# A change to a kernel

A Trainium2 kernel in raw Bass. Each change is traced through the code before it is run; then its result is given, and at the end why.

## The inputs

From the reference program:

~~~python
D_MODEL = 1024
BATCH = 1
SEQ = 256
DEPTH = 2
CTX_LEN = 256
GRID_W = 64
MLA_HEADS = 4
QK_NOPE = 64
QK_ROPE = 32
V_DIM = 64
Q_LORA = 256
KV_LORA = 128
ATTN_W = MLA_HEADS * V_DIM
Q_BLOCK = 128
ROPE_BASE = 10000.0
AXIS_DIM = QK_ROPE // 2
AXIS_FREQS = AXIS_DIM // 2
CONV_W = 256
CONV_K = 31
FOURIER_W = 256
FOURIER_GROUPS = 4
FOURIER_GDIM = FOURIER_W // FOURIER_GROUPS
SGU_W = 256
SGU_GROUPS = 4
SGU_GDIM = SGU_W // SGU_GROUPS
CHUNK = 128
MIX_W = ATTN_W + CONV_W + FOURIER_W + SGU_W
Q_OFF = 0
KV_OFF = Q_OFF + Q_LORA
ROPE_OFF = KV_OFF + KV_LORA
CONV_OFF = ROPE_OFF + QK_ROPE
FOUR_OFF = CONV_OFF + 2 * CONV_W
SGU_OFF = FOUR_OFF + FOURIER_W
GATE_OFF = SGU_OFF + 2 * SGU_W
IN_DIM = GATE_OFF + MIX_W
RMS_EPS = 1e-6
LN_EPS = 1e-5
N_MIX_HEADS = 16
HEAD_DIM = D_MODEL // N_MIX_HEADS
N_HEADS_DIL = 6
DILATED_PAIRS = ((128, 1), (512, 4), (2048, 16))
N_HEADS_DIFF = 4
DIFF_QK_DIM = HEAD_DIM // 2
N_HEADS_SB = 6
D_IN = sum(IN_SIZES)
D_FF = 2816
NORM_EPS = 1e-6
def setup_inputs(seed=0):
    out = dict(first_inputs(seed))
    for name, value in second_inputs(seed + 1).items():
        if name != "x":
            out[name + "_2"] = value
    return out
def setup_inputs(seed=0):
    import zlib
    import numpy as np
    out = dict(_drawn_inputs(seed))
    spreads = {}
    factors = {'ctx': 4.5,
     'b_ada': 3.865,
     'norm_g': 5.325,
     'q_norm_g': 8.0,
     'kv_norm_g': 8.0,
     'conv_b': 8.0,
     'conv_ln_g': 8.0,
     'conv_ln_b': 35.131,
     'b_pw': 25.939,
     'b_fourier': 23.341,
     'sgu_ln_g': 8.0,
     'sgu_ln_b': 8.0,
     'diff_subln_gain_2': 14.577}
    for name, (base, spread) in spreads.items():
        noise = np.random.default_rng([zlib.crc32(name.encode()), seed]).standard_normal(out[name].shape)
        drawn = base * np.exp(spread * noise) if base else spread * noise
        out[name] = __import__('jax').numpy.asarray(drawn.astype(out[name].dtype))
    for name, factor in factors.items():
        out[name] = (out[name] * factor).astype(out[name].dtype)
    return out
~~~

## The kernel

This version passes the check below. Parts that the changes do not touch are left out, as marked.

~~~python
from contextlib import ExitStack
import numpy as np
import concourse.bass as bass
from concourse import mybir
F32 = mybir.dt.float32
F32R = mybir.dt.float32r
ACT = mybir.ActivationFunctionType
ALU = mybir.AluOpType
AXX = mybir.AxisListType.X
P = 128
D = 1024
KD = D // P
T = 256
# ... lines 14 to 24 left out
FG_DIM = 64
ADA_SLOTS = 12
WIN_SLOTS = [(416, 256), (672, 256), (0, 256), (256, 160), (928, 256), (1184, 256), (1440, 256),
# ... lines 28 to 34 stand in the diff
FFN_CHUNKS = FF // P
FFN_SLOTS = 3 * FFN_PAIRS
# ... lines 37 to 42 stand in the diff
        self.sems, self.counts = {}, {}
    def sem(self, stage):
        if stage not in self.sems:
            self.sems[stage] = self.ctx.enter_context(self.nc.semaphore(stage))
        return self.sems[stage]
    def done(self, stage, *key):
        s = self.sem(stage)
        self.counts[stage] = self.counts.get(stage, 0) + 1
        self.table[(stage,) + key] = self.counts[stage]
        return s, 1
    def at(self, stage, *key):
        return self.sem(stage), self.table.get((stage,) + key, 1)
def constants():
# ... lines 56 to 58 left out
    ident = np.eye(P, dtype=f)
# ... lines 60 to 63 left out
    scale = 1.0 / np.sqrt(T * FG_DIM)
# ... lines 65 to 70 left out
    rows = T // 64
# ... lines 72 to 76 left out
    for d in range(ROPE):
        ax, half, fr = d // 16, (d % 16) // 8, d % 8
# ... lines 79 to 111 left out
PB = projection_banks()
# ... lines 113 to 120 left out
YB = [{(t, h): 2 * t + h for t in range(4) for h in range(2)}, {(t, h): 4 + 2 * t + h for t in range(2) for h in range(2)}]
# ... lines 122 to 125 left out
for s, (_, kind, blocks) in enumerate(MIX_SLOTS):
# ... lines 127 to 132 left out
for _, kind, blocks, _ in PROJ2_AHEAD + PROJ2_STEPS:
    PB2.setdefault((kind, blocks[0]), 6 + len(PB2) % 2)
QKSC = [0.125] * 3 + [1.0] * 3 + [32 ** -0.5] * 2 + [1.0] * 2 + [0.125] * 3 + [1.0] * 3
SB_GROUPS = (range(0, 4), range(4, N_SB))
SB_OUT = (2, 3, 0)
UNIT_HEAD = list(range(N_DIL)) + [h for d in range(N_DIFF) for h in (None, N_DIL + d)]
def program(nc, I, out, table):
    ctx = ExitStack()
    with ctx:
        def sb(name, shape, scope=ctx, dt=F32):
            return scope.enter_context(nc.sbuf_tensor(name, shape, dt))
        M = Marks(nc, ctx, table)
        done, at = M.done, M.at
# ... lines 146 to 150 left out
        X = sb("residual", [P, 2, D])
        KB = sb("const_base", [P, C_END])
        vec = sb("vectors", [P, 3, P])
        vT = sb("vectors_T", [P, 3, P])
        ada = sb("ada", [P, 2, 24, 2])
        adag = sb("ada_gain", [P, KD, 2])
        stat = sb("stat", [P, 64])
# ... lines 158 to 160 left out
        pre_row = ytmp[:, :, :].rearrange("p a b -> p (a b)")
        lam_in = sb("lambda_in", [P, 2, 128])
        lamv = sb("lambda", [P, 2, 8])
        first = ctx.enter_context(ExitStack())
# ... lines 165 to 196 left out
        CG = carve(4 * SEGP).rearrange("p (j s n) -> p j s n", j=2, s=2)
# ... lines 198 to 201 left out
        U = carve(1024).rearrange("p (j n) -> p j n", j=2)
# ... lines 203 to 211 left out
        XN2 = sb("x_scaled_2", [P, 2, D])
        HX = sb("input_split", [P, KD, 2, T], dt=F32R)
        HH, HL = HX[:, :, 0, :], HX[:, :, 1, :]
        HBH = sb("hidden_high", [P, 2, T], dt=F32R)
        HBL = sb("hidden_low", [P, 2, T], dt=F32R)
        hbuf = sb("hidden", [P, 2, T])
        sgate = sb("silu_gate", [P, 2, T])
        gsum = sb("gate_sum", [P, 2, T])
# ... lines 220 to 231 left out
        ident, ones = KB[:, C_ID:C_ID + P], KB[:, C_ONES:C_ONES + P]
# ... lines 233 to 239 left out
        B = [ctx.enter_context(nc.psum_tensor(f"bank{i}", [P, 512], F32)) for i in range(8)]
        slot_loaded = [M.sem(f"slot{i}_loaded") for i in range(RING)]
        s_silu, s_h, s_hh, s_hl = (M.sem(n) for n in ("silu_ready", "hidden_ready", "hidden_high_ready", "hidden_low_ready"))
        s_gate, s_up = M.sem("gate_sum_ready"), M.sem("up_sum_ready")
        s_high, s_low, s_used = (M.sem(n) for n in ("unit_high_ready", "unit_low_ready", "unit_used"))
# ... lines 245 to 280 left out
        for kind, n in SITES:
            if kind == "ffn":
                add(("ffn", n), [None] * FFN_SLOTS)
            else:
                w = I["w_in_2"][n]
                two_part.update(len(SLOTS) + s for s, ((b0, b1), _, _) in enumerate(MIX_SLOTS) if b1 != b0 + 1)
                add(("win2", n), [colslot(w, P * b0, 256) if b1 == b0 + 1 else ((colslot(w, P * b0, P)[0], colslot(w, P * b1, P)[0]), P) for (b0, b1), _, _ in MIX_SLOTS])
                add(("wout2", n), [rows2(I["w_out_2"][n], s) for s in range(4)])
        UNITS2, unit_base = [], []
        for kind, n in SITES:
            unit_base.append(len(UNITS2))
            if kind == "ffn":
# ... lines 293 to 299 stand in the diff
        unit_base.append(len(UNITS2))
        last_unit = {m: U for U, (m, _, _) in enumerate(UNITS2)}
# ... lines 302 to 316 left out
        def rows(n):
            return slot(n).rearrange("p (r n) -> p r n", r=2)
        def step(v, j, per):
            return v if j is None else j * per + v
        def y_out(i, t, hf):
            return (s_used, unit_base[i + 1]) if (t, hf) == (1, 1) else at("y_ready", "site", i, t, hf)
        def unit_source(U):
            n, half, kind = UNITS2[U]
# ... lines 325 to 352 left out
        def _(sp):
            def fill(n, src, w):
                if n - RING in last_unit:
                    sp.wait_ge(s_low, last_unit[n - RING] + 1)
                elif n >= RING:
                    sp.wait_ge(*at(*LAST[n - RING]))
                if n in two_part:
                    for q in range(2):
                        sp.dma_start(cols(n)[:, :, q * P:(q + 1) * P], src[q]).then_inc(slot_loaded[n % RING], 16)
                    return
                dst = cols(n, w) if w else rows(n)
                sp.dma_start(dst, src).then_inc(slot_loaded[n % RING], 16)
            sp.dma_start(vec[:, 0, :], I["k_vec1"][0]).then_inc(M.sem("vec_loaded"), 16)
            sp.dma_start(vec[:, 1, :], I["k_vec1"][1]).then_inc(M.sem("vec_loaded"), 16)
            sp.dma_start(vec[:, 2, :], I["k_vec2"]).then_inc(M.sem("vec_loaded"), 16)
            sp.dma_start(KB[:, 0:C_DD], I["k_base"][:, 0:C_DD]).then_inc(M.sem("vec_loaded"), 16)
            n_first = base[("ffn", 0)]
            for n in range(n_first):
                fill(n, *SLOTS[n])
            def ffn(idx):
                g = I["w_ffn_gate_2"][idx // 2, idx % 2].rearrange("(k p) (i n) -> i p k n", p=P, n=256)
                u = I["w_ffn_up_2"][idx // 2, idx % 2].rearrange("(k p) (i n) -> i p k n", p=P, n=256)
                d = I["w_ffn_down_2"][idx // 2, idx % 2].rearrange("(i r p) n -> i p r n", r=2, p=P)
# ... lines 376 to 388 stand in the diff
                else:
                    for s in range(base[("win2", n)], base[("wout2", n)] + 4):
                        fill(s, *SLOTS[s])
            for t in range(2):
                for hf in range(2):
                    sp.wait_ge(*at("x_new", 5, t, hf))
                    cut = slice(hf * 512, (hf + 1) * 512)
                    sp.dma_start(out[0].rearrange("(t p) d -> t p d", p=P)[t][:, cut], X[:, t, cut]).then_inc(M.sem("stored"), 16)
            sp.wait_ge(M.sem("stored"), 64)
        SW = 7 * 16
        @block.gpsimd
        def _(pool):
            def load(dst, src, stage):
                pool.dma_start(dst, src).then_inc(M.sem(stage), 16)
# ... lines 403 to 455 left out
            load(gain_row[:, :], I["final_g"].partition_broadcast(P), "final_loaded")
            small_weights(0)
            layer(0)
# ... lines 459 to 465 stand in the diff
            load(alibi[:, :, :].rearrange("p h n -> p (h n)"), I["k_alibi"], "alibi_loaded")
            for i, (kind, n) in enumerate(SITES):
                if kind == "mix":
                    pool.wait_ge(M.sem("base_loaded"), 48)
                    for h in range(N_SB):
                        pool.wait_ge(*at("softplus_ready", n, h))
                        pool.tensor_tensor(ZP[:, h, :], ZP[:, h, :], full, ALU.mult).then_inc(*done("softplus_masked", n, h))
# ... lines 473 to 479 stand in the diff
        def _(act):
            A = act.activation
            for t in range(2):
                act.dma_start(X[:, t, :], I["x"][0].rearrange("(t p) d -> t p d", p=P)[t]).then_inc(M.sem("x_loaded"), 16)
            for t in range(2):
                act.dma_start(XC[:, t, :], I["ctx"][0].rearrange("(t p) d -> t p d", p=P)[t]).then_inc(M.sem("x_loaded"), 16)
            act.wait_ge(*at("vec_T", 0))
            act.wait_ge(*at("silu_zeroed"))
            A(CS[:, :, 0:2], vT[:, 0, R_C:R_C + 16].rearrange("p (v k) -> p k v", v=2), ACT.Silu).then_inc(*done("silu_c"))
# ... lines 489 to 520 left out
            def layer(L):
# ... lines 522 to 542 left out
                for j in range(2):
# ... lines 544 to 548 left out
                    src = B[PB[L]["a", j]][:, 0:nq].rearrange("p (s n) -> p s n", n=T)
# ... lines 550 to 625 left out
                def weights(i):
                    seg, h, par = UNITS[i] + (i % 2,)
# ... lines 628 to 637 left out
                UNITS = [(seg, h) for seg in range(nq // T) for h in range(HEADS)]
# ... lines 639 to 659 left out
            def high(U, j=None):
                act.wait_ge(*at_slot(UNITS2[U][0], j))
                if U >= SPLIT:
                    act.wait_ge(s_used, step(U - SPLIT + 1, j, 6))
                A(unit_in(WH, U), unit_source(U), ACT.Copy).then_inc(s_high, 1)
            layer(0)
# ... lines 666 to 672 stand in the diff
                    act.wait_ge(*x_half(1, t, hf))
                A(XN2[:, t, :], X[:, t, :], ACT.Square, accum_out=stat[:, t:t + 1]).then_inc(*done("final_squares", t))
                act.wait_ge(*at("final_squares", t))
                A(stat[:, 8 + t:9 + t], stat[:, t:t + 1], ACT.Sqrt, bias=eps[:, 0:1], scale=1.0 / D).then_inc(*done("final_root", t))
            def site_norm(i):
                for t in range(2):
                    for hf in range(2):
                        act.wait_ge(*(at("x_new", i - 1, t, hf) if i else at("final_scaled", t)))
                        A(unread, X[:, t, hf * 512:(hf + 1) * 512], ACT.Square, accum_out=stat[:, 2 * t + hf:2 * t + hf + 1]).then_inc(*done("sum_squares", "site", i, t, hf))
                        if hf == 0:
                            act.wait_ge(*at("sum_squares", "site", i, t, 0))
# ... lines 684 to 692 stand in the diff
                    for hf in range(2):
                        act.wait_ge(*y_out(i, t, hf))
                        A(unread, B[4 + 2 * t + hf][:, :], ACT.Square, accum_out=stat[:, 32 + 2 * t + hf:33 + 2 * t + hf]).then_inc(*done("y_squares", i, t, hf))
                        if hf == 0:
                            act.wait_ge(*at("y_squares", i, t, 0))
                            A(stat[:, 36 + t:37 + t], stat[:, 32 + 2 * t:33 + 2 * t], ACT.Identity, bias=e, scale=by).then_inc(*done("y_squares", i, t, "scaled"))
                    act.wait_ge(*at("y_squares", i, t, 1))
                    A(stat[:, 38 + t:39 + t], stat[:, 33 + 2 * t:34 + 2 * t], ACT.Sqrt, bias=stat[:, 36 + t:37 + t], scale=by).then_inc(*done("y_root", i, t))
            def ffn(i, n):
                f0 = n * FFN_CHUNKS
                def silu(par, ready, free):
                    act.wait_ge(s_gate, ready)
                    if free is not None:
                        act.wait_ge(s_h, free)
                    A(sgate[:, par, :], gsum[:, par, :], ACT.Silu).then_inc(s_silu, 1)
                def hidden_high(par, ready, used, j=None):
                    act.wait_ge(s_h, ready)
                    if used is not None:
                        act.wait_ge(s_used, step(used + 1, j, 6))
                    A(HBH[:, par, :], hbuf[:, par, :], ACT.Copy).then_inc(s_hh, 1)
# ... lines 713 to 715 left out
                hidden_high(0, f0 + 1, None)
                high(a + 7)
                high(a + 8)
                silu(1, f0 + 2, f0 if n else None)
                hidden_high(1, f0 + 2, None)
# ... lines 721 to 727 stand in the diff
                    hidden_high(0, step(f + 1, j, 2), a - 1, j)
                    for U in split[1:4]:
                        high(U, j)
                    silu(1, step(f + 2, j, 2), step(f, j, 2))
# ... lines 732 to 741 stand in the diff
                    if 1 not in tiles:
                        return
                    b = blocks[0]
                    if kind == "qk" and b % 2 == 0:
                        act.wait_ge(s_used, u0 + unit + 1)
                        A(FQ[:, b, :], B[PB2["qk", b]][:, 0:T], ACT.Copy, scale=QKSC[b]).then_inc(*done("qk_ready_act", n, b))
# ... lines 748 to 771 left out
                for group in SB_GROUPS:
# ... lines 773 to 775 left out
                    for h in group:
                        act.wait_ge(*at("z_part", "abs", n, h))
                        A(ZE[:, h, :], ZE[:, h, :], ACT.Exp, scale=-1.0).then_inc(*done("z_part", "exp", n, h))
# ... lines 779 to 793 stand in the diff
                        act.wait_ge(*at("lambda_part", "sums", m))
                        A(lamv[:, m, 2:4], lamv[:, m, 0:2], ACT.Exp).then_inc(*done("lambda_exp", m))
# ... lines 796 to 798 left out
        def _(dve):
            TS, STT, TTn, CP = dve.tensor_scalar, dve.scalar_tensor_tensor, dve.tensor_tensor, dve.tensor_copy
            dve.wait_ge(*at("vec_transposed"))
            CP(vT[:, :, :], B[0][:, 0:384].rearrange("p (b n) -> p b n", b=3)).then_inc(*done("vec_T", 0))
# ... lines 803 to 829 left out
            def layer(L):
# ... lines 831 to 951 left out
                UNITS = [(seg, h) for seg in range(nq // T) for h in range(HEADS)]
                def row_max(i):
                    seg, h, par = UNITS[i] + (i % 2,)
# ... lines 955 to 957 left out
                def row_scale(i):
                    seg, h, par = UNITS[i] + (i % 2,)
# ... lines 960 to 966 left out
                def gated_heads(p):
                    seg, j = UNITS[2 * p][0], UNITS[2 * p][1] // 2
                    src = B[4 + j][:, 0:T] if L == 0 else B[3][:, j * T:(j + 1) * T]
# ... lines 970 to 987 left out
                if L == 0:
                    split_low(23)
                    branch_low(0)
                    branch_low(1)
# ... lines 992 to 998 stand in the diff
                        dve.wait_ge(*at("y_ready", "b1", L, t, hf))
                        dve.wait_ge(*at("gate_row_ready", L, t // 2, hf))
# ... lines 1001 to 1004 left out
                        TTn(ytmp[:, hf, :], B[YB[L][t, hf]][:, :], GB[:, t // 2, hf * 512:(hf + 1) * 512], ALU.mult).then_inc(*done("out_scaled", "b1", L, t, hf))
                        if (t, hf) in ADDED[L]:
                            x = xt(t)[:, hf * 512:(hf + 1) * 512]
                            dve.wait_ge(*at("out_scaled", "b1", L, t, hf))
                            TTn(x, x, ytmp[:, hf, :], ALU.add).then_inc(*done("x_added", L, t, hf))
# ... lines 1010 to 1013 left out
            def conv_steps(L):
                nseg = 2 if L == 0 else 1
                for k in range(CONV_K):
                    for j in range(2):
                        accv = cacc[:, j, 0:nseg * T].rearrange("p (s n) -> p s n", n=T)
                        src = CG[:, j, 0:nseg, k:k + T]
# ... lines 1020 to 1027 left out
            def low(U, j=None):
                dve.wait_ge(s_high, step(U + 1, j, 6))
                TTn(unit_in(WL, U), unit_source(U), unit_in(WH, U).bitcast(F32), ALU.subtract).then_inc(s_low, 1)
# ... lines 1031 to 1038 left out
            def lambdas():
# ... lines 1040 to 1044 left out
                for m in range(2):
                    init = LAM_INIT[m]
                    dve.wait_ge(*at("lambda_exp", m))
                    STT(lamv[:, m, 4:5], lamv[:, m, 3:4], init, lamv[:, m, 2:3], ALU.subtract, ALU.subtract).then_inc(*done("lambda_part", "ready", m))
                    TS(lamv[:, m, 5:6], vT[:, 2, R_SUB + m:R_SUB + m + 1], 1.0 - init, None, ALU.mult).then_inc(*done("lambda_part", "gain", m))
            def site_norm(i):
                if i == 0:
                    dve.wait_ge(*at("final_scaled", 1))
                for t in range(2):
# ... lines 1054 to 1066 stand in the diff
                    dve.wait_ge(M.sem("gain_loaded"), 16 * (i + 1))
                    cut = slice(hf * 512, (hf + 1) * 512)
                    TTn(XN2[:, t, cut], B[4 + 2 * t + hf][:, :], gain_row[:, cut], ALU.mult).then_inc(*done("y_gained", i, t, hf))
                def update(t):
                    dve.wait_ge(*at("y_root", i, t))
                    sc = stat[:, 40 + t:41 + t]
                    dve.reciprocal(sc, stat[:, 38 + t:39 + t]).then_inc(*done("y_scale", i, t))
                    dve.wait_ge(*at("y_scale", i, t))
                    for hf in range(2):
# ... lines 1076 to 1087 stand in the diff
                    dve.wait_ge(s_used, step(used, j, 6))
                    dve.reduce_sum(gsum[:, par, :], B[2 * par][:, :].rearrange("p (h n) -> p n h", h=2), AXX).then_inc(s_gate, 1)
                def product(par, used, ready, j=None):
                    dve.wait_ge(s_used, step(used, j, 6))
                    dve.reduce_sum(hbuf[:, par, :], B[2 * par + 1][:, :].rearrange("p (h n) -> p n h", h=2), AXX).then_inc(s_up, 1)
                    dve.wait_ge(s_up, ready)
                    dve.wait_ge(s_silu, ready)
                    TTn(hbuf[:, par, :], hbuf[:, par, :], sgate[:, par, :], ALU.mult).then_inc(s_h, 1)
                def hidden_low(par, ready):
                    dve.wait_ge(s_hh, ready)
                    TTn(HBL[:, par, :], hbuf[:, par, :], HBH[:, par, :].bitcast(F32), ALU.subtract).then_inc(s_hl, 1)
# ... lines 1099 to 1103 left out
                low(a + 7)
                gate_sum(1, a + 3)
                low(a + 8)
                product(1, a + 4, f0 + 2)
                hidden_low(1, f0 + 2)
# ... lines 1109 to 1115 stand in the diff
                    product(0, a + 2, step(f + 1, j, 2), j)
                    hidden_low(0, step(f + 1, j, 2))
                    for U in split[1:3]:
                        low(U, j)
                    gate_sum(1, a + 4, j)
                    for U in split[3:4]:
                        low(U, j)
                    product(1, a + 5, step(f + 2, j, 2), j)
# ... lines 1124 to 1132 stand in the diff
                    if 1 not in tiles:
                        return
                    b = blocks[0]
                    if kind == "v":
                        dve.wait_ge(s_used, u0 + unit + 2)
                        src = B[PB2["v", b]][:, :].rearrange("p (t b n) -> p t b n", t=2, b=2)
# ... lines 1139 to 1194 left out
                for b in range(2):
# ... lines 1196 to 1199 left out
                    STT(OB2[:, b, :], OB2[:, b, :], lamv[:, n, 5:6], sgate[:, b, :], ALU.mult, ALU.mult).then_inc(*done("o_part", n, "normed", b))
                    dve.wait_ge(*at("o_part", n, "normed", b))
                    split_out(3 + b, OB2[:, b, :], "o_ready")
                for group in SB_GROUPS:
                    for h in group:
                        dve.wait_ge(*at("z_part", "ln", n, h))
                        STT(ZP[:, h, :], B[h % 4][:, 0:384], 0.0, ZE[:, h, :], ALU.max, ALU.add).then_inc(*done("softplus_ready", n, h))
# ... lines 1207 to 1220 stand in the diff
                (ffn if kind == "ffn" else mix)(i, n)
                site_tail(i)
        @block.tensor
        def _(pe):
            mm, tr = pe.matmul, pe.transpose
            readers = {b: [] for b in range(8)}
            def hand_over(b, *reads):
                old, readers[b] = readers[b], list(reads)
                return old
# ... lines 1230 to 1256 left out
            def three(o, lhs, rhs, start, stop):
                for m, (x, y) in enumerate(((0, 0), (0, 1), (1, 0))):
                    last = mm(o, lhs(x), rhs(y), start=start and m == 0, stop=stop and m == 2, skip_group_check=True)
                return last
# ... lines 1261 to 1267 left out
            def layer(L):
# ... lines 1269 to 1302 left out
                def project_split(name, j, u, reader):
                    key = (name,) if j is None else (name, j)
                    bank = PB[0][name if j is None else key]
# ... lines 1306 to 1324 left out
                def project(name, j, n, lhs, out_rows, ncol, reader, first=False):
# ... lines 1326 to 1329 left out
                    bank = PB[L][name if j is None else key]
# ... lines 1331 to 1523 left out
                UNITS = [(seg, h) for seg in range(nq // T) for h in range(HEADS)]
# ... lines 1525 to 1534 left out
                def transposes(i, qt):
                    seg, h = UNITS[i]
                    bank = 2 + qt if L == 0 else 2
# ... lines 1538 to 1543 left out
                def weighted(p):
                    seg, j = UNITS[2 * p][0], UNITS[2 * p][1] // 2
                    k0, nk = (0, 4) if seg == 0 else (2, 2)
                    bank, c = (4 + j, 0) if L == 0 else (3, j * T)
# ... lines 1548 to 1565 left out
                def out_row(s, r):
# ... lines 1567 to 1575 left out
                    for t in range(nt):
                        for hf in range(2):
                            final = s == 3 and r == 1
                            start = s == 0 and r == 0
                            o, tok, half = B[YB[L][t, hf]][:, :], slice(t * P, (t + 1) * P), slice(hf * 512, (hf + 1) * 512)
# ... lines 1581 to 1618 left out
                            out_row(s, r)
                for j in range(2):
                    pe.wait_ge(*at("attn_ready", L, nq // T - 1, j))
# ... lines 1622 to 1672 stand in the diff
                    pe.wait_ge(*at(*r))
                gate_up(0, a, f0 if n else None, None, i)
# ... lines 1675 to 1690 stand in the diff
                    U, b = u0 + unit, blocks[0]
                    if kind == "qk":
                        for r in hand_over(PB2[kind, b], ("qk_ready_act" if b % 2 == 0 else "qk_ready_dve", n, b)):
                            pe.wait_ge(*at(*r))
                        pe.wait_ge(s_low, U + 1)
                        feature_major(B[PB2[kind, b]][:, 0:T], U, i if unit == 0 else None).then_inc(s_used, 1)
                    else:
                        if 0 in tiles:
                            for r in hand_over(PB2[kind, b], ("v2_ready", n, b)):
                                pe.wait_ge(*at(*r))
                        pe.wait_ge(s_low, U + 2)
                        wide = [w[:, U % SPLIT:U % SPLIT + 2, :].rearrange("p u (k n) -> p k u n", k=8) for w in W]
                        for t in tiles:
                            o = B[PB2[kind, b]][:, t * T:(t + 1) * T].rearrange("p (u n) -> p u n", u=2)
                            for k in range(KD):
                                last = three(o, lambda x: H[x][:, k, t * P:(t + 1) * P], lambda y: wide[y][:, k], k == 0, k == KD - 1)
                        if 1 in tiles:
                            last.then_inc(s_used, 2)
# ... lines 1709 to 1721 left out
                def value(h, u):
# ... lines 1723 to 1726 left out
                    src = SS[:, u % 4, :]
# ... lines 1728 to 1760 left out
                    mm(b[:, T:384], FQ[p0:p0 + 64, kb, P:T], FQ[p0:p0 + 64, qb, P:T], start=False, stop=False, skip_group_check=True).then_inc(*done("z_ready", n, h))
                def less_sums(h):
# ... lines 1763 to 1778 stand in the diff
                    pe.wait_ge(*at("ob_part", "square", n, b))
                    for r in hand_over(4 + b, ("ob_part", "root", n, b)):
# ... lines 1781 to 1797 left out
                for h in range(N_SB):
# ... lines 1799 to 1802 left out
                    pe.wait_ge(*at("weight_ready", n, h))
                    pe.wait_ge(*at("v2_ready", n, 5))
# ... lines 1805 to 1812 stand in the diff
                site_norm(i)
                (ffn if kind == "ffn" else mix)(i, n)
INPUTS = ["x", "c", "ctx", "c_ctx", "w_ada", "w_in", "w_uq", "w_ukv", "w_pw", "w_fourier", "sgu_ln_g", "sgu_ln_b", "w_s", "b_s",
          "w_out", "final_g", "norm_gains_2", "w_ffn_gate_2", "w_ffn_up_2", "w_ffn_down_2", "w_in_2", "w_out_2", "diff_lambda_2"]
VECTORS = ["b_ada", "norm_g", "q_norm_g", "kv_norm_g", "conv_w", "conv_b", "conv_ln_g", "conv_ln_b", "b_pw", "b_fourier"]
def kernel(**inputs):
# ... lines 1819 to 1824 left out
    arrays = {n: _np.ascontiguousarray(a[n]) for n in INPUTS if n not in ("c", "c_ctx")}
    banks = []
    for L in range(2):
        rows = [a[n][L].reshape(-1, 128) for n in VECTORS] + [a["c"].reshape(-1, 128), a["c_ctx"].reshape(-1, 128)]
        rows.append(_np.zeros((128 - sum(r.shape[0] for r in rows), 128), _np.float32))
# ... lines 1830 to 1836 stand in the diff
        nc = _bacc.Bacc("TRN2", target_bir_lowering=False, num_devices=1)
        I = {n: nc.dram_tensor("in_" + n, v.shape, _mybir.dt.from_np(v.dtype), kind="ExternalInput").ap() for n, v in arrays.items()}
        out = nc.dram_tensor("out_0", (1, 256, 1024), _mybir.dt.float32, kind="ExternalOutput").ap()
        program(nc, I, out, table)
# ... lines 1841 to 1846 left out
~~~

## The check

Each version is built for the chip and then run in the instruction-level simulator with its race detector on. The run must end, and the outputs must be finite and agree with the reference within bounds. A version can fail by a data race, a semaphore race, a deadlock, NaN or inf, wrong values, a read of memory that it has not written, or a refusal by the build. The simulator fills memory that was never written with NaN and refuses most reads of bytes that still belong to an earlier tile. The race detector takes semaphore waits and drains, with what follows from them, as order. Queue order serves between TensorE's matmuls and transposes, except in the row-tile case below; on another engine it does not order a compute instruction's write after an earlier compute instruction's read, whatever the distance. It also counts as data races, when nothing orders them, two engines on one PSUM bank and 32-partition quadrant, reads included; two matmuls from different row tiles of one tiling mode into one bank and quadrant; and two Pool instructions in which different Q7 cores both read or both write the same 16 partitions, the cores being counted from each operand's start partition. A wait on an engine's compute instruction covers its earlier compute instructions. Most reads of SBUF or PSUM bytes last written under another tensor's name are refused, padding included.

## Change 1, to the kernel above

~~~diff
--- before.py
+++ after.py
@@ -28,7 +28,7 @@
              (1696, 256), (1952, 256), (2208, 256), (2464, 256)]
 WOUT_ORDER = ((1, 2, 3, 0), (1, 2, 3, 0))
 R_BADA, R_NORM, R_QN, R_KVN, R_CW, R_CB, R_CLG, R_CLB, R_BPW, R_BF, R_C = 0, 24, 32, 34, 35, 97, 99, 101, 103, 105, 107
-R_SUB = 0
+R_SUB, R_PRE = 0, 2
 N_DIL, N_DIFF, N_SB = 6, 4, 6
 FF = 2816
 FFN_PAIRS = FF // (2 * P)
@@ -37,6 +37,8 @@
 NEG = -1.0e30
 RING = 3
 SPLIT = 6
+EARLY = 2
+WARM = 4
 class Marks:
     def __init__(self, nc, ctx, table):
         self.nc, self.ctx, self.table = nc, ctx, table
@@ -293,7 +295,9 @@
                 b0 = base[("ffn", n)]
                 for q in range(FFN_PAIRS):
                     m = b0 + 3 * q
-                    UNITS2 += [(m, 0, "c"), (m + 1, 0, "c")] + ([(m - 1, 1, "r")] if q else []) + [(m, 1, "c"), (m + 1, 1, "c"), (m + 2, 0, "r")]
+                    back = [(m - 1, 1, "r")] if q else []
+                    late = q == FFN_PAIRS - 1
+                    UNITS2 += [(m, 0, "c"), (m + 1, 0, "c")] + ([] if late else back) + [(m, 1, "c"), (m + 1, 1, "c")] + (back if late else []) + [(m + 2, 0, "r")]
                 UNITS2.append((b0 + FFN_SLOTS - 1, 1, "r"))
             else:
                 UNITS2 += [(base[("win2", n)] + q // 2, q % 2, "c") for q in range(24)] + [(base[("wout2", n)] + q // 2, q % 2, "r") for q in range(8)]
@@ -376,13 +380,15 @@
                 b0 = base[("ffn", idx)]
                 for q, src in enumerate((g, u, d)):
                     fill(b0 + q, src[0], 0 if q == 2 else 256)
-                with sp.Fori(0, FFN_PAIRS - 1) as j:
+                with sp.Fori(0, FFN_PAIRS - 2) as j:
                     for q, src in enumerate((g, u, d)):
                         n = b0 + 3 + q
                         sp.wait_ge(s_low, j * 6 + (last_unit[n - RING] + 1))
                         s = src[bass.ds(j + 1, 1)]
                         dst = cols(n) if q < 2 else rows(n)
                         sp.dma_start(dst, s.rearrange("i p a n -> p (i a) n")).then_inc(slot_loaded[n % RING], 16)
+                for q, src in enumerate((g, u, d)):
+                    fill(b0 + 3 * (FFN_PAIRS - 1) + q, src[FFN_PAIRS - 1], 0 if q == 2 else 256)
             for kind, n in SITES:
                 if kind == "ffn":
                     ffn(n)
@@ -459,7 +465,7 @@
             layer(1)
             pool.wait_ge(*at("x_added", 1, 1, 1))
             pool.wait_ge(*at("x_updated", "b1", 1, 1, 0))
-            load(pre_row, I["norm_gains_2"][0, 0].partition_broadcast(P), "pre_loaded")
+            load(pre_row[:, 512:D], I["norm_gains_2"][0, 0, 512:D].partition_broadcast(P), "pre_loaded")
             pool.wait_ge(*at("final_scaled", 1))
             load(gain_row[:, :], I["norm_gains_2"][0, 1].partition_broadcast(P), "gain_loaded")
             pool.wait_ge(*at("attn", 1, 0, 1))
@@ -473,7 +479,7 @@
                 if i < 5:
                     nxt = i + 1
                     pool.wait_ge(*at("x_scaled", "site", i, 1, 1))
-                    load(pre_row, I["norm_gains_2"][nxt // 3, 2 * (nxt % 3)].partition_broadcast(P), "pre_loaded")
+                    load(pre_row[:, 512:D], I["norm_gains_2"][nxt // 3, 2 * (nxt % 3), 512:D].partition_broadcast(P), "pre_loaded")
                     pool.wait_ge(*at("y_gained", i, 1, 1))
                     load(gain_row[:, :], I["norm_gains_2"][nxt // 3, 2 * (nxt % 3) + 1].partition_broadcast(P), "gain_loaded")
         @block.scalar
@@ -666,7 +672,7 @@
             layer(1)
             A(stat[:, 60:61], eps[:, 0:1], ACT.Sqrt)
             act.wait_ge(*at("attn", 1, 0, 1))
-            for unit in range(3):
+            for unit in range(EARLY):
                 high(unit)
             for t in range(2):
                 for hf in range(2):
@@ -684,9 +690,14 @@
                             A(stat[:, 4 + t:5 + t], stat[:, 2 * t:2 * t + 1], ACT.Identity, bias=eps[:, 0:1], scale=1.0 / D).then_inc(*done("sum_squares", "site", i, t, "scaled"))
                     act.wait_ge(*at("sum_squares", "site", i, t, 1))
                     A(stat[:, 8 + t:9 + t], stat[:, 2 * t + 1:2 * t + 2], ACT.Sqrt, bias=stat[:, 4 + t:5 + t], scale=1.0 / D).then_inc(*done("rms_ready", "site", i, t))
-                for b in range(4):
-                    act.wait_ge(*at("x_T", "site", i, b))
-                    A(HH[:, 2 * b:2 * b + 2, :], B[b][:, :].rearrange("p (q n) -> p q n", q=2), ACT.Copy).then_inc(*done("input_high", i, b))
+                for c in range(4):
+                    act.wait_ge(*at("x_T", "site", i, c))
+                    if c >= 2:
+                        act.wait_ge(*at("input_ready", i, c - 2))
+                    A(HH[:, c, :], B[4 + c % 2][:, c // 2 * T:(c // 2 + 1) * T], ACT.Copy, scale=vT[:, 2, R_PRE + 8 * i + c:R_PRE + 8 * i + c + 1]).then_inc(*done("input_high", i, c))
+                for c in (4, 6):
+                    act.wait_ge(*at("x_T", "site", i, c))
+                    A(HH[:, c:c + 2, :], B[c // 2][:, :].rearrange("p (q n) -> p q n", q=2), ACT.Copy).then_inc(*done("input_high", i, c))
             def site_tail(i):
                 for t in range(2):
                     e, by = (eps[:, 3:4], 4.0 / D) if SITES[i][0] == "ffn" else (eps[:, 0:1], 1.0 / D)
@@ -721,7 +732,7 @@
                 high(a + 9)
                 high(a + 10)
                 def pair(a, f, j=None):
-                    split = [U for U in range(a + 6, a + 12) if U < min(len(UNITS2), unit_base[i + 1] + 3)]
+                    split = list(range(a + 6, a + 12))
                     for U in split[0:1]:
                         high(U, j)
                     silu(0, step(f + 1, j, 2), step(f - 1, j, 2))
@@ -732,10 +743,18 @@
                     hidden_high(1, step(f + 2, j, 2), a + 2, j)
                     for U in split[4:]:
                         high(U, j)
-                with act.Fori(0, FFN_PAIRS - 2) as j:
+                with act.Fori(0, FFN_PAIRS - 3) as j:
                     pair(a + 5, f0 + 2, j)
-                pair(a + 5 + 6 * (FFN_PAIRS - 2), f0 + FFN_CHUNKS - 2)
+                pair(a + 5 + 6 * (FFN_PAIRS - 3), f0 + FFN_CHUNKS - 4)
+                a, f = a + 5 + 6 * (FFN_PAIRS - 2), f0 + FFN_CHUNKS - 2
+                high(a + 6)
+                silu(0, f + 1, f - 1)
+                hidden_high(0, f + 1, a - 1)
+                for U in range(a + 7, min(len(UNITS2), a + 7 + EARLY)):
+                    high(U)
+                silu(1, f + 2, f)
                 A(stat[:, 60:61], eps[:, 0:1], ACT.Sqrt)
+                hidden_high(1, f + 2, a + 4)
             def mix(i, n):
                 u0 = unit_base[i]
                 def projected(unit, kind, blocks, tiles):
@@ -779,15 +798,18 @@
                     for h in group:
                         act.wait_ge(*at("z_part", "exp", n, h))
                         A(ZE[:, h, :], ZE[:, h, :], ACT.Ln, bias=1.0).then_inc(*done("z_part", "ln", n, h))
+                    if group == SB_GROUPS[0]:
+                        high(u0 + 30)
+                        high(u0 + 31)
                 for h in range(N_SB):
                     act.wait_ge(*at("log_weight", n, h))
                     A(ZP[:, h, :], ZE[:, h, :], ACT.Exp).then_inc(*done("weight_ready", n, h))
                 A(stat[:, 60:61], eps[:, 0:1], ACT.Sqrt)
-                for U in range(u0 + 24, u0 + 29):
-                    high(U + SPLIT)
+                for U in range(u0 + 32, u0 + 32 + EARLY):
+                    high(U)
             for i, (kind, n) in enumerate(SITES):
                 site_norm(i)
-                for unit in range(3, SPLIT):
+                for unit in range(EARLY, SPLIT):
                     high(unit_base[i] + unit)
                 if i == 1:
                     for m in range(2):
@@ -992,7 +1014,7 @@
                     for u in range(24, 30):
                         split_low(u)
                 if L:
-                    for unit in range(3):
+                    for unit in range(EARLY):
                         low(unit)
                 for t in range(nt):
                     for hf in range(2):
@@ -1054,13 +1076,17 @@
                     dve.wait_ge(*at("rms_ready", "site", i, t))
                     dve.reciprocal(stat[:, 12 + t:13 + t], stat[:, 8 + t:9 + t]).then_inc(*done("inverse", "rms", "site", i, t))
                     dve.wait_ge(*at("inverse", "rms", "site", i, t))
+                    cut = slice(0, 512)
+                    TS(XN2[:, t, cut], X[:, t, cut], stat[:, 12 + t:13 + t], None, ALU.mult).then_inc(*done("x_scaled", "site", i, t, 0))
                     dve.wait_ge(M.sem("pre_loaded"), 16 * (i + 1))
-                    for hf in range(2):
-                        cut = slice(hf * 512, (hf + 1) * 512)
-                        STT(XN2[:, t, cut], X[:, t, cut], stat[:, 12 + t:13 + t], pre_row[:, cut], ALU.mult, ALU.mult).then_inc(*done("x_scaled", "site", i, t, hf))
-                for b in range(4):
-                    dve.wait_ge(*at("input_high", i, b))
-                    TTn(HL[:, 2 * b:2 * b + 2, :], B[b][:, :].rearrange("p (q n) -> p q n", q=2), HH[:, 2 * b:2 * b + 2, :].bitcast(F32), ALU.subtract).then_inc(*done("input_ready", i, b))
+                    cut = slice(512, D)
+                    STT(XN2[:, t, cut], X[:, t, cut], stat[:, 12 + t:13 + t], pre_row[:, cut], ALU.mult, ALU.mult).then_inc(*done("x_scaled", "site", i, t, 1))
+                for c in range(4):
+                    dve.wait_ge(*at("input_high", i, c))
+                    STT(HL[:, c, :], B[4 + c % 2][:, c // 2 * T:(c // 2 + 1) * T], vT[:, 2, R_PRE + 8 * i + c:R_PRE + 8 * i + c + 1], HH[:, c, :].bitcast(F32), ALU.mult, ALU.subtract).then_inc(*done("input_ready", i, c))
+                for c in (4, 6):
+                    dve.wait_ge(*at("input_high", i, c))
+                    TTn(HL[:, c:c + 2, :], B[c // 2][:, :].rearrange("p (q n) -> p q n", q=2), HH[:, c:c + 2, :].bitcast(F32), ALU.subtract).then_inc(*done("input_ready", i, c))
             def site_tail(i):
                 def gained(t, hf):
                     dve.wait_ge(*at("y_squares", i, t, hf))
@@ -1076,12 +1102,10 @@
                         cut = slice(hf * 512, (hf + 1) * 512)
                         dve.wait_ge(*at("y_gained", i, t, hf))
                         STT(X[:, t, cut], XN2[:, t, cut], sc, X[:, t, cut], ALU.mult, ALU.add).then_inc(*done("x_new", i, t, hf))
-                gained(0, 0)
-                gained(0, 1)
-                gained(1, 0)
-                update(0)
-                gained(1, 1)
-                update(1)
+                for t in range(2):
+                    gained(t, 0)
+                    gained(t, 1)
+                    update(t)
             def ffn(i, n):
                 f0 = n * FFN_CHUNKS
                 def gate_sum(par, used, j=None):
@@ -1109,7 +1133,7 @@
                 low(a + 9)
                 low(a + 10)
                 def pair(a, f, j=None):
-                    split = [U for U in range(a + 6, a + 12) if U < min(len(UNITS2), unit_base[i + 1] + 3)]
+                    split = list(range(a + 6, a + 12))
                     gate_sum(0, a + 1, j)
                     for U in split[0:1]:
                         low(U, j)
@@ -1124,9 +1148,19 @@
                     hidden_low(1, step(f + 2, j, 2))
                     for U in split[4:]:
                         low(U, j)
-                with dve.Fori(0, FFN_PAIRS - 2) as j:
+                with dve.Fori(0, FFN_PAIRS - 3) as j:
                     pair(a + 5, f0 + 2, j)
-                pair(a + 5 + 6 * (FFN_PAIRS - 2), f0 + FFN_CHUNKS - 2)
+                pair(a + 5 + 6 * (FFN_PAIRS - 3), f0 + FFN_CHUNKS - 4)
+                a, f = a + 5 + 6 * (FFN_PAIRS - 2), f0 + FFN_CHUNKS - 2
+                gate_sum(0, a + 1)
+                low(a + 6)
+                product(0, a + 2, f + 1)
+                hidden_low(0, f + 1)
+                gate_sum(1, a + 3)
+                for U in range(a + 7, min(len(UNITS2), a + 7 + EARLY)):
+                    low(U)
+                product(1, a + 4, f + 2)
+                hidden_low(1, f + 2)
             def mix(i, n):
                 u0 = unit_base[i]
                 def projected(unit, kind, blocks, tiles):
@@ -1207,14 +1241,17 @@
                     for h in group:
                         dve.wait_ge(*at("z_less_sum", n, h))
                         STT(ZE[:, h, :], B[h % 4][:, 0:384], 0.0, gap, ALU.min, ALU.add).then_inc(*done("log_weight", n, h))
+                    if group == SB_GROUPS[0]:
+                        low(u0 + 30)
+                        low(u0 + 31)
                 for b in range(3):
                     dve.wait_ge(*at("attn3", n, 2 * b + 1))
                     split_out(5 + b, B[SB_OUT[b]][:, 0:T], "o_ready")
-                for U in range(u0 + 24, u0 + 29):
-                    low(U + SPLIT)
+                    if b:
+                        low(u0 + 31 + b)
             for i, (kind, n) in enumerate(SITES):
                 site_norm(i)
-                for unit in range(3, SPLIT):
+                for unit in range(EARLY, SPLIT):
                     low(unit_base[i] + unit)
                 if i == 1:
                     lambdas()
@@ -1622,51 +1659,58 @@
                 for r in range(2):
                     out_row(3, r)
             def site_norm(i):
+                for r in hand_over(0):
+                    pe.wait_ge(*at(*r))
+                for _ in range(WARM if i else 3 * WARM):
+                    mm(B[0][:, :], ident, KB[:, 0:512], start=True, stop=True)
                 for t in range(2):
-                    for b in range(4):
-                        pe.wait_ge(*at("x_scaled", "site", i, t, b // 2))
-                        if t == 0:
-                            for r in hand_over(b, ("input_ready", i, b)):
+                    for c in range(KD):
+                        pe.wait_ge(*at("x_scaled", "site", i, t, c // 4))
+                        bank, half = (4 + c % 2, c // 2) if c < 4 else (c // 2, c % 2)
+                        if t == 0 and half == 0:
+                            for r in hand_over(bank, ("input_ready", i, c + 2 if c < 4 else c)):
                                 pe.wait_ge(*at(*r))
-                        for q in range(2):
-                            c = 2 * b + q
-                            last = tr(B[b][:, q * T + t * P:q * T + (t + 1) * P], XN2[:, t, c * P:(c + 1) * P], ident)
-                        if t:
-                            last.then_inc(*done("x_T", "site", i, b))
+                        last = tr(B[bank][:, half * T + t * P:half * T + (t + 1) * P], XN2[:, t, c * P:(c + 1) * P], ident)
+                        if t and c in (0, 1, 2, 3):
+                            last.then_inc(*done("x_T", "site", i, c))
+                        if t and c in (5, 7):
+                            last.then_inc(*done("x_T", "site", i, c - 1))
+            def input_part(i, k):
+                if k < 4 or k % 2 == 0:
+                    pe.wait_ge(*at("input_ready", i, k))
             W, H, HB = (WH, WL), (HH, HL), (HBH, HBL)
             def feature_major(o, U, site=None):
                 for k in range(KD):
-                    if site is not None and k % 2 == 0:
-                        pe.wait_ge(*at("input_ready", site, k // 2))
+                    if site is not None:
+                        input_part(site, k)
                     last = three(o, lambda x: unit_in(W[x], U)[:, k, :], lambda y: H[y][:, k, :], k == 0, k == KD - 1)
                 return last
             def wide_product(b, U, site):
                 for k in range(KD):
-                    if site is not None and k % 2 == 0:
-                        pe.wait_ge(*at("input_ready", site, k // 2))
+                    if site is not None:
+                        input_part(site, k)
                     mm(b[:, :].rearrange("p (h n) -> p h n", h=2), unit_in(WH, U)[:, k, :], HX[:, k, :, :], start=(k == 0), stop=False, skip_group_check=True)
                     last = mm(b[:, 0:T], unit_in(WL, U)[:, k, :], HH[:, k, :], start=False, stop=(k == KD - 1), skip_group_check=True)
                 return last
             def ffn(i, n):
                 f0 = n * FFN_CHUNKS
-                for t in range(2):
-                    for hf in range(2):
-                        for r in hand_over(4 + 2 * t + hf, ("x_new", i, t, hf)):
-                            pe.wait_ge(*at(*r))
                 def gate_up(par, U, free, j=None, site=None):
                     if free is not None:
                         pe.wait_ge(s_h, free)
                     for q in range(2):
                         pe.wait_ge(s_low, step(U + q + 1, j, 6))
                         wide_product(B[2 * par + q], U + q, site if q == 0 else None).then_inc(s_used, 1)
-                def down(par, U, ready, first, final, j=None):
+                def down_row(par, U, t, first, final):
+                    for hf in range(2):
+                        last = three(B[4 + 2 * t + hf][:, :], lambda x: HB[x][:, par, t * P:(t + 1) * P], lambda y: W[y][:, U % SPLIT, hf * 512:(hf + 1) * 512], first, final)
+                        if final and (t, hf) != (1, 1):
+                            last.then_inc(*done("y_ready", "site", i, t, hf))
+                    return last
+                def down(par, U, ready, first, j=None):
                     pe.wait_ge(s_hl, ready)
                     pe.wait_ge(s_low, step(U + 1, j, 6))
                     for t in range(2):
-                        for hf in range(2):
-                            last = three(B[4 + 2 * t + hf][:, :], lambda x: HB[x][:, par, t * P:(t + 1) * P], lambda y: W[y][:, U % SPLIT, hf * 512:(hf + 1) * 512], first, final)
-                            if final and (t, hf) != (1, 1):
-                                last.then_inc(*done("y_ready", "site", i, t, hf))
+                        last = down_row(par, U, t, first, False)
                     last.then_inc(s_used, 1)
                 a = unit_base[i]
                 for r in hand_over(0) + hand_over(1):
@@ -1675,16 +1719,30 @@
                 for r in hand_over(2) + hand_over(3):
                     pe.wait_ge(*at(*r))
                 gate_up(1, a + 2, f0 if n else None)
-                down(0, a + 4, f0 + 1, True, False)
+                for t in range(2):
+                    for hf in range(2):
+                        for r in hand_over(4 + 2 * t + hf, ("x_new", i, t, hf)):
+                            pe.wait_ge(*at(*r))
+                down(0, a + 4, f0 + 1, True)
                 def pair(a, f, j=None):
                     gate_up(0, a, step(f - 1, j, 2), j)
-                    down(1, a + 2, step(f, j, 2), False, False, j)
+                    down(1, a + 2, step(f, j, 2), False, j)
                     gate_up(1, a + 3, step(f, j, 2), j)
-                    down(0, a + 5, step(f + 1, j, 2), False, False, j)
-                with pe.Fori(0, FFN_PAIRS - 2) as j:
+                    down(0, a + 5, step(f + 1, j, 2), False, j)
+                with pe.Fori(0, FFN_PAIRS - 3) as j:
                     pair(a + 5, f0 + 2, j)
-                pair(a + 5 + 6 * (FFN_PAIRS - 2), f0 + FFN_CHUNKS - 2)
-                down(1, a + 6 * FFN_PAIRS - 1, f0 + FFN_CHUNKS, False, True)
+                pair(a + 5 + 6 * (FFN_PAIRS - 3), f0 + FFN_CHUNKS - 4)
+                a, f = a + 5 + 6 * (FFN_PAIRS - 2), f0 + FFN_CHUNKS - 2
+                gate_up(0, a, f - 1)
+                gate_up(1, a + 2, f)
+                down(1, a + 4, f, False)
+                for t in range(2):
+                    for par in range(2):
+                        pe.wait_ge(s_hl, f + 1 + par)
+                        pe.wait_ge(s_low, a + 6 + par)
+                        last = down_row(par, a + 5 + par, t, False, par == 1)
+                        if t:
+                            last.then_inc(s_used, 1)
             def mix(i, n):
                 u0 = unit_base[i]
                 def product(unit, kind, blocks, tiles):
@@ -1763,16 +1821,17 @@
                     pe.wait_ge(*at("softplus_masked", n, h))
                     mm(B[h % 4][:, 0:384], ntri, ZP[:, h, :], start=False, stop=False, skip_group_check=True)
                     mm(B[h % 4][:, P:T], negones, ZP[:, h, T:384], start=False, stop=True, skip_group_check=True).then_inc(*done("z_less_sum", n, h))
-                def out_rows(k):
+                def out_rows(k, tiles=(0, 1)):
                     U = u0 + 24 + k
                     pe.wait_ge(s_low, U + 1)
                     pe.wait_ge(*at("o_ready", n, k))
-                    for t in range(2):
+                    for t in tiles:
                         for hf in range(2):
                             last = three(B[4 + 2 * t + hf][:, :], lambda x: H[x][:, k, t * P:(t + 1) * P], lambda y: W[y][:, U % SPLIT, hf * 512:(hf + 1) * 512], k == 0, k == KD - 1)
                             if k == KD - 1 and (t, hf) != (1, 1):
                                 last.then_inc(*done("y_ready", "site", i, t, hf))
-                    last.then_inc(s_used, 1)
+                    if 1 in tiles:
+                        last.then_inc(s_used, 1)
                 for h in SB_GROUPS[0]:
                     z(h)
                 for b in range(2):
@@ -1805,8 +1864,10 @@
                     hv = N_DIL + N_DIFF + h
                     mm(o[:, 0:T], FV[:, 0, hv * 64:(hv + 1) * 64], ZP[:, h, 0:T], start=True, stop=False, skip_group_check=True)
                     mm(o[:, P:T], FV[:, 1, hv * 64:(hv + 1) * 64], ZP[:, h, T:384], start=False, stop=True, skip_group_check=True).then_inc(*done("attn3", n, h))
-                for k in range(5, KD):
-                    out_rows(k)
+                out_rows(5)
+                for t in range(2):
+                    out_rows(6, (t,))
+                    out_rows(7, (t,))
             layer(0)
             layer(1)
             for i, (kind, n) in enumerate(SITES):
@@ -1830,7 +1891,8 @@
         banks.append(_np.concatenate(rows))
     arrays["k_vec1"] = _np.stack(banks)
     rows = [_np.concatenate([a["diff_subln_gain_2"][m]] * 2)[None] for m in range(2)]
-    rows.append(_np.zeros((128 - 2, 128), _np.float32))
+    rows += [a["norm_gains_2"][l, 2 * q].reshape(-1, 128) for l in range(2) for q in range(3)]
+    rows.append(_np.zeros((128 - 50, 128), _np.float32))
     arrays["k_vec2"] = _np.concatenate(rows)
     arrays.update(constants())
     def build(table):
~~~

### Trace

1. Hunks in order.
   - R_PRE = 2, EARLY = 2 and WARM = 4 are new constants.
   - UNITS2: in the last FFN pair the `back` unit moves after the second gate and up units.
   - Sync queue: the weight loop drops to FFN_PAIRS - 2 trips, and the last pair is filled outside it.
   - Pool: `pre_row` loads only columns 512:D.
   - Scalar: early highs go from 3 to EARLY. `site_norm` reads B[4]/B[5] by quarter-chunks with a gain scale, then B[2] and B[3]. The FFN last pair is written out, and highs move in `mix`.
   - Vector: mirrored lows, an unscaled-gain first half of XN2, HL formed by `STT` with vT, and `site_tail` reordered.
   - Tensor: warm matmuls into B[0], transposes into banks 4, 5, 2, 3, the last FFN pair row by row, and `out_rows` by tile.
   - Host: `k_vec2` gains 48 rows.

2. FFN unit numbering. FF = 2816 gives FFN_PAIRS = 11 and FFN_CHUNKS = 22. Pair 0 holds a..a+4, and pairs 1 to 9 hold six units each from a+5. Pair 10 starts at a' = a+5+54 = a+59, with gate a', up a'+1, gate a'+2, up a'+3, back a'+4, down a'+5, and the final down a'+6. TensorE uses `gate_up(0, a, f - 1)`, `gate_up(1, a + 2, f)`, `down(1, a + 4, f, False)`, then rows with a+5 and a+6. The orders match.

3. Do the scalar and vector sides produce units in that order? The prologue reaches a+10. Fori has 8 trips of six, covering a+11 to a+58. The pair at a+53 covers a+59 to a+64, and `high(a + 6)` gives a+65 = a'+6. The loop indexes UNITS2 only at regular positions, and the irregular pair is addressed without j. The vector side runs the same counts, so s_high and s_low stay aligned.

4. Weight refill. Trip j waits for `j * 6 + (last_unit[n - RING] + 1)`. For the down slot of pair 0 the last unit is a+7; for pair 8, at j = 8, it is a+55, which is 48 later. The tail `fill` uses last_unit directly, so the down slot of pair 9 waits for a'+4, which does not depend on the down slot of pair 10. No cycle appears.

5. s_used at the FFN end. Row t = 0 reads units a'+5 and a'+6 without an increment; row t = 1 increments after each. The last one equals unit_base[i+1], which `y_out` expects for (1,1). For t = 0 and for (1,0), `y_ready` is incremented when `par == 1`. Tail reads of banks 4 and 5 may run while banks 6 and 7 are written; those are different banks.

6. Gain data. The host rows are two subln rows, then for l and q eight rows of norm_gains_2[l, 2q]. Site i = 3l + q starts at row 2 + 8i, and 2 + 48 + 78 = 128 rows. vT[:, 2, R_PRE + 8i + c] therefore holds features c*128 to c*128+127 for chunk c. Chunks 0 to 3 are columns 0:512, exactly the half that `TS` leaves ungained, so each half gets its gain once. The scalar engine waits for vec_T at its start, and VectorE reaches that order through `input_high`.

7. Warm matmuls write B[0] before any x_scaled wait. Could VectorE still be reading B[0]? After an FFN, TensorE has waited `s_hl, f + 1 + par` up to f+2, which covers the earlier gate sums. After `mix`, `out_rows(7, ...)` waits o_ready 7, whose split reads B[0] (SB_OUT[2]). `hand_over(0)` covers whatever else was registered. The loads of KB beyond C_DD are left out.

8. Mix units. U = u0+29, 30 and 31 serve out_rows 5 to 7, and lows u0+30 and u0+31 now follow group 0. The highs need s_used u0+25 and u0+26, which are out_rows 0 and 1; their place on TensorE is in left-out lines. `low(u0 + 31 + b)` for b = 1, 2 gives u0+32 and u0+33, matching EARLY.

9. The `site_norm` banks on TensorE. `bank, half = (4 + c % 2, c // 2) if c < 4` gives c=0: B[4] columns 0:256; c=1: B[5] 0:256; c=2: B[4] 256:512; c=3: B[5] 256:512. Chunks 4 and 5 use B[2], and 6 and 7 use B[3]. At t = 0, c = 0 takes over B[4] and c = 1 takes over B[5], waiting for registered readers. Chunks 2 and 3 have half = 1, so they wait for none.

10. At t = 1 the queue runs tr c=0 into B[4] columns 128:256 with `x_T` incremented at once, then c=1 into B[5] with its increment, then c=2 into B[4] columns 384:512. The condition is `if t and c in (0, 1, 2, 3)`, so each chunk has its own count. Let the counter be v before the site: c=0 gives v+1, c=1 v+2, c=2 v+3, c=3 v+4.

11. The scalar engine for c = 0 waits only for `at("x_T", "site", i, 0)`, that is v+1, and reads B[4][:, 0:256] into HH. Is the c=2 transpose into B[4] ordered against that read? TensorE's only wait before it is `x_scaled, i, 1, c // 4`, the same mark already met for c=0. TensorE does not wait for input_high or input_ready there. In the other direction, v+1 does not cover the later transpose at v+3. Nothing orders the pair.

12. Does some scalar-side guard close it? `if c >= 2: act.wait_ge(*at("input_ready", i, c - 2))` keeps the scalar read of c=2 after the vector read of c=0 in the same bank. That orders scalar against vector only. The vector `STT` for c=0 also reads B[4], after input_high c=0, with no tie to tr c=2. The pair c=1 and c=3 repeats this on B[5].

13. Columns differ (0:256 against 384:512), but the Trainium skill's PSUM page says that a TensorE write and a ScalarE or VectorE access to one bank and quadrant at once collide even at disjoint columns. The check counts such unordered pairs as races. The removed code marked a bank ready only after both chunks of it had been written, so the protection went with it.

14. The later chunks are sound. `x_T` for c = 4 and 6 is incremented at c = 5 and 7, after each bank's last write. `input_part` waits for every k < 4 and for even k above.

15. Ranking. The unordered bank sharing in step 11 occurs at site 0 already and rests wholly on printed lines. The rest closes, or depends on left-out lines without a visible fault. The forecast is a PSUM bank conflict between the transpose of chunk 2 and the scalar copy of chunk 0.

Verdict before the run: it fails with a data race (chance of passing: 8 in 100).

### Result

The version failed with a data race.

~~~text
PsumBankConflict: PSUM bank conflict (core 0): Activation READ(bank4) and the earlier PE WRITE(bank4) both use PSUM bank 4, partitions 0-31, and nothing orders them: the earlier instruction is PE instruction #1612 and engine Activation is only synchronized with PE instructions through #1610.
Prior Instruction I-7044 :  PE Matmult wait:S[x_scaled]>=11 out=[dt.float32@bank4_set+384:[[512, 128], [1, 128]]] in=[dt.float32@const_base_set:[[3272, 128], [1, 128]], dt.float32@x_scaled_2_set+1280:[[2048, 128], [1, 128]]] start_tensor_calc=True stop_tensor_calc=True is_transpose=True tile_size=(128, 128) tile_position=(0, 0)  update:S[x_T]++1
Current Instruction I-1146 : ACT Activation wait:S[x_T]>=17 out=[dt.float32r@input_split_set:[[4096, 128], [1, 256]]] in=[dt.float32@bank4_set:[[512, 128], [1, 256]], 0, dt.float32@vectors_T_set+258:[[384, 128], [1, 1]], 0] func=ActivationFunctionType.Copy  update:S[input_high]++1
~~~

## Trying a fix

Step 11 found it: I-7044, PE #1612, is chunk 2's t = 1 transpose (bank4+384, x_scaled_2+1280); I-1146 is site 0's chunk 0 copy (vectors_T+258), whose x_T>=17 reaches only #1610. Each copy must await its bank's last transpose; bank 5 likewise.

~~~diff
--- before.py
+++ after.py
@@ -692,5 +692,5 @@
                     A(stat[:, 8 + t:9 + t], stat[:, 2 * t + 1:2 * t + 2], ACT.Sqrt, bias=stat[:, 4 + t:5 + t], scale=1.0 / D).then_inc(*done("rms_ready", "site", i, t))
                 for c in range(4):
-                    act.wait_ge(*at("x_T", "site", i, c))
+                    act.wait_ge(*at("x_T", "site", i, c % 2 + 2))
                     if c >= 2:
                         act.wait_ge(*at("input_ready", i, c - 2))
~~~

Chunks 0 and 2 now wait for chunk 2's transpose, chunks 1 and 3 for chunk 3's, so every transpose into B[4] or B[5] precedes its first read; the vector reads follow through `input_high`. TensorE waits on neither engine between these transposes, so no cycle arises, and no count changes. The remaining risk is a fault hidden behind this one, likeliest in the moved `mix` units 30 and 31, whose TensorE order is left out. Chance of passing: 82 in 100.

The patched version passed the check.

The run confirms the cure: the check passes, bank 5 included. Each bank is read only after its last transpose; the chunk 0 copy gives up its overlap with the transposes of chunks 1 and 2. "TensorE waits on neither engine" is false: before each of these transposes it waits for VectorE's `x_scaled`, which chunk 0 of the same t has already met, and at t = 0 chunks 0 and 1 also wait for the registered readers of their banks. No cycle arises all the same: those readers belong to earlier work, and VectorE gives every `x_scaled` mark of the site before its first wait for `input_high`. The forecast guessed at left-out lines for `mix`. The patched version was not run on a chip.

## Why change 1 failed

The check's rule decides: two engines on one PSUM bank and 32-partition quadrant must be ordered. Before the change, TensorE's `if t:` released bank b only after the loop `for q in range(2)` had written both chunks, and the scalar copy read the whole bank after that mark.

The Trainium skill's PSUM page says such a collision raises status 1004 and mostly corrupts the read. On a chip the copy could read wrong data if the two overlap; that was not run.

The trace in hindsight. The forecast was right. Steps 10 and 11 decided it: they name the chunk 2 transpose against the scalar copy of chunk 0, the exact pair in the message. With v = 16, step 10's v+1 is the reported 17. Step 1 is wrong about "quarter-chunks": each of those scalar copies reads one whole chunk, which is half a bank.

The repeat on bank 5 in step 12 was not reported, though the patch mends it too. Steps 7 and 8 left the KB loads beyond `C_DD` and the place of `out_rows` 0 and 1 to unprinted lines; the patched version keeps both and passes.

To carry over. When a change splits a per-bank ready mark into per-chunk marks, list every later matmul or transpose into the same PSUM bank. Check that each one in the same 32-partition quadrant is either covered by the mark that lets another engine read or ordered after that read, since disjoint columns do not help.
